# Second FFN: the weight block sums of the second up unit moved from GpSimd to VectorE

A Trainium2 kernel in raw Bass, reviewed for correctness before it was run.

## The reference

~~~python
import math
import jax, jax.numpy as jnp
from jax import lax
import numpy as np
D_MODEL = 1024
BATCH = 1
SEQ = 512
DEPTH = 1
N_SUBLAYERS = 3
N_MOD = 3
D_FF = 2816
POOL_WINDOWS = (2, 4, 8, 16)
POOL_GROUPS = len(POOL_WINDOWS)
POOL_WIDTH = D_MODEL // 2
POOL_GROUP_DIM = POOL_WIDTH // POOL_GROUPS
N_HEADS = 8
QK_NOPE_DIM = 64
QK_ROPE_DIM = 32
V_HEAD_DIM = 64
QK_HEAD_DIM = QK_NOPE_DIM + QK_ROPE_DIM
Q_LORA_RANK = 384
KV_LORA_RANK = 256
MLA_WIDTH = N_HEADS * V_HEAD_DIM
ROPE_THETA = 10000.0
Q_BLOCK = 128
ATTN_SCALE = 1.0 / math.sqrt(QK_HEAD_DIM)
NORM_EPS = 1e-6
IN_SPLITS = (POOL_WIDTH, Q_LORA_RANK, KV_LORA_RANK, QK_ROPE_DIM, D_MODEL, D_MODEL)
IN_WIDTH = sum(IN_SPLITS)
kernel_name = "hybrid_pool_mla_macaron_adaln"
def rms_norm(x, g):
    xf = x.astype(jnp.float32)
    y = xf * lax.rsqrt(jnp.mean(xf * xf, axis=-1, keepdims=True) + NORM_EPS)
    return (y * g.astype(jnp.float32)).astype(x.dtype)
def modulate(h, shift, scale):
    return h * (1.0 + scale[:, None, :]) + shift[:, None, :]
def swiglu(h, w_in, w_out):
    gu = h @ w_in
    g, u = jnp.split(gu, 2, axis=-1)
    return (jax.nn.silu(g) * u) @ w_out
def rope_tables(positions):
    inv_freq = ROPE_THETA ** (-jnp.arange(0, QK_ROPE_DIM, 2, dtype=jnp.float32) / QK_ROPE_DIM)
    ang = positions.astype(jnp.float32)[..., None] * inv_freq
    ang = jnp.concatenate([ang, ang], axis=-1)
    return jnp.cos(ang), jnp.sin(ang)
def apply_rope(x, cos, sin):
    xf = x.astype(jnp.float32)
    x1, x2 = jnp.split(xf, 2, axis=-1)
    rot = jnp.concatenate([-x2, x1], axis=-1)
    return (xf * cos + rot * sin).astype(x.dtype)
def causal_multiscale_pool(u):
    B, S, _ = u.shape
    uf = u.astype(jnp.float32).reshape(B, S, POOL_GROUPS, POOL_GROUP_DIM)
    cs = jnp.pad(jnp.cumsum(uf, axis=1), ((0, 0), (1, 0), (0, 0), (0, 0)))
    t = jnp.arange(S)
    outs = []
    for g, w in enumerate(POOL_WINDOWS):
        hi = cs[:, 1:, g]
        lo = cs[:, jnp.maximum(t + 1 - w, 0), g]
        cnt = jnp.minimum(t + 1, w).astype(jnp.float32)
        outs.append((hi - lo) / cnt[None, :, None])
    pooled = jnp.stack(outs, axis=2)
    return (pooled - uf).astype(u.dtype)
def causal_mla_attention(q_nope, q_rope, k_nope, k_rope, v):
    S = q_nope.shape[1]
    outs = []
    for i in range(S // Q_BLOCK):
        q0, q1 = i * Q_BLOCK, (i + 1) * Q_BLOCK
        s = (jnp.einsum('bqhd,bkhd->bhqk', q_nope[:, q0:q1], k_nope[:, :q1])
             + jnp.einsum('bqhr,bkr->bhqk', q_rope[:, q0:q1], k_rope[:, :q1]))
        s = s.astype(jnp.float32) * ATTN_SCALE
        mask = jnp.arange(q1)[None, :] <= (q0 + jnp.arange(Q_BLOCK))[:, None]
        s = jnp.where(mask, s, jnp.float32(-1e30))
        p = jax.nn.softmax(s, axis=-1).astype(v.dtype)
        outs.append(jnp.einsum('bhqk,bkhd->bqhd', p, v[:, :q1]))
    return jnp.concatenate(outs, axis=1)
def setup_inputs(seed: int = 0) -> dict:
    key = jax.random.key(seed)
    ks = jax.random.split(key, 32)
    f32 = jnp.float32
    def w(k, shape, fan_in, gain=1.0):
        return jax.random.normal(k, shape, f32) * (gain * fan_in ** -0.5)
    def gain(k, shape):
        return jnp.ones(shape, f32) + 0.05 * jax.random.normal(k, shape, f32)
    L = DEPTH
    x = jax.random.normal(ks[0], (BATCH, SEQ, D_MODEL), f32)
    c = jax.random.normal(ks[1], (BATCH, D_MODEL), f32)
    offs = jax.random.randint(ks[2], (BATCH, 1), 0, 256, dtype=jnp.int32)
    positions = jnp.arange(SEQ, dtype=jnp.int32)[None, :] + offs
    return {
        "x": x,
        "c": c,
        "positions": positions,
        "w_ada": w(ks[3], (L, D_MODEL, N_SUBLAYERS * N_MOD * D_MODEL), D_MODEL, 0.5),
        "b_ada": 0.05 * jax.random.normal(ks[4], (L, N_SUBLAYERS * N_MOD * D_MODEL), f32),
        "norm_ffn1": gain(ks[5], (L, D_MODEL)),
        "w_ffn1_in": w(ks[6], (L, D_MODEL, 2 * D_FF), D_MODEL),
        "w_ffn1_out": w(ks[7], (L, D_FF, D_MODEL), D_FF),
        "norm_mix": gain(ks[8], (L, D_MODEL)),
        "w_in": w(ks[9], (L, D_MODEL, IN_WIDTH), D_MODEL),
        "pool_grp": w(ks[10], (L, POOL_GROUPS, POOL_GROUP_DIM, POOL_GROUP_DIM), POOL_GROUP_DIM),
        "pool_scale": gain(ks[11], (L, POOL_WIDTH)),
        "w_pool_proj": w(ks[12], (L, POOL_WIDTH, D_MODEL), POOL_WIDTH),
        "q_a_norm": gain(ks[13], (L, Q_LORA_RANK)),
        "w_q_up": w(ks[14], (L, Q_LORA_RANK, N_HEADS * QK_HEAD_DIM), Q_LORA_RANK),
        "kv_a_norm": gain(ks[15], (L, KV_LORA_RANK)),
        "w_kv_up": w(ks[16], (L, KV_LORA_RANK, N_HEADS * (QK_NOPE_DIM + V_HEAD_DIM)), KV_LORA_RANK),
        "q_norm_nope": gain(ks[17], (L, QK_NOPE_DIM)),
        "q_norm_rope": gain(ks[18], (L, QK_ROPE_DIM)),
        "k_norm_nope": gain(ks[19], (L, QK_NOPE_DIM)),
        "k_norm_rope": gain(ks[20], (L, QK_ROPE_DIM)),
        "w_mla_proj": w(ks[21], (L, MLA_WIDTH, D_MODEL), MLA_WIDTH),
        "w_out": w(ks[22], (L, D_MODEL, D_MODEL), D_MODEL),
        "norm_ffn2": gain(ks[23], (L, D_MODEL)),
        "w_ffn2_in": w(ks[24], (L, D_MODEL, 2 * D_FF), D_MODEL),
        "w_ffn2_out": w(ks[25], (L, D_FF, D_MODEL), D_FF),
    }
def reference(x, c, positions, w_ada, b_ada, norm_ffn1, w_ffn1_in, w_ffn1_out,
              norm_mix, w_in, pool_grp, pool_scale, w_pool_proj, q_a_norm, w_q_up,
              kv_a_norm, w_kv_up, q_norm_nope, q_norm_rope, k_norm_nope, k_norm_rope,
              w_mla_proj, w_out, norm_ffn2, w_ffn2_in, w_ffn2_out):
    B, S, D = x.shape
    cos, sin = rope_tables(positions)
    c_act = jax.nn.silu(c)
    split_pts = list(np.cumsum(IN_SPLITS)[:-1])
    for l in range(DEPTH):
        mod = (c_act @ w_ada[l] + b_ada[l]).reshape(B, N_SUBLAYERS, N_MOD, D)
        h = modulate(rms_norm(x, norm_ffn1[l]), mod[:, 0, 0], mod[:, 0, 1])
        x = x + 0.5 * mod[:, 0, 2][:, None, :] * swiglu(h, w_ffn1_in[l], w_ffn1_out[l])
        h = modulate(rms_norm(x, norm_mix[l]), mod[:, 1, 0], mod[:, 1, 1])
        u_pool, q_lat, kv_lat, k_rope, g_pool, g_mla = jnp.split(h @ w_in[l], split_pts, axis=-1)
        pooled = causal_multiscale_pool(u_pool).reshape(B, S, POOL_GROUPS, POOL_GROUP_DIM)
        pooled = jnp.einsum('bsgc,gcd->bsgd', pooled, pool_grp[l]).reshape(B, S, POOL_WIDTH)
        br_pool = (pooled * pool_scale[l]) @ w_pool_proj[l]
        q = (rms_norm(q_lat, q_a_norm[l]) @ w_q_up[l]).reshape(B, S, N_HEADS, QK_HEAD_DIM)
        q_nope, q_rope = q[..., :QK_NOPE_DIM], q[..., QK_NOPE_DIM:]
        kv = (rms_norm(kv_lat, kv_a_norm[l]) @ w_kv_up[l]).reshape(
            B, S, N_HEADS, QK_NOPE_DIM + V_HEAD_DIM)
        k_nope, v = kv[..., :QK_NOPE_DIM], kv[..., QK_NOPE_DIM:]
        q_nope = rms_norm(q_nope, q_norm_nope[l])
        k_nope = rms_norm(k_nope, k_norm_nope[l])
        q_rope = apply_rope(rms_norm(q_rope, q_norm_rope[l]), cos[:, :, None, :], sin[:, :, None, :])
        k_rope = apply_rope(rms_norm(k_rope, k_norm_rope[l]), cos, sin)
        attn = causal_mla_attention(q_nope, q_rope, k_nope, k_rope, v).reshape(B, S, MLA_WIDTH)
        br_mla = attn @ w_mla_proj[l]
        merged = jax.nn.sigmoid(g_pool) * br_pool + jax.nn.sigmoid(g_mla) * br_mla
        x = x + mod[:, 1, 2][:, None, :] * (merged @ w_out[l])
        h = modulate(rms_norm(x, norm_ffn2[l]), mod[:, 2, 0], mod[:, 2, 1])
        x = x + 0.5 * mod[:, 2, 2][:, None, :] * swiglu(h, w_ffn2_in[l], w_ffn2_out[l])
    return x
_drawn_inputs = setup_inputs
def setup_inputs(seed=0):
    import zlib
    import numpy as np
    out = dict(_drawn_inputs(seed))
    spreads = {}
    factors = {'norm_ffn1': 6.693,
     'norm_mix': 7.062,
     'pool_scale': 7.093,
     'q_a_norm': 8.0,
     'w_q_up': 2.83,
     'kv_a_norm': 8.0,
     'q_norm_nope': 8.0,
     'q_norm_rope': 8.0,
     'k_norm_nope': 8.0,
     'k_norm_rope': 8.0,
     'norm_ffn2': 7.54}
    for name, (base, spread) in spreads.items():
        noise = np.random.default_rng([zlib.crc32(name.encode()), seed]).standard_normal(out[name].shape)
        drawn = base * np.exp(spread * noise) if base else spread * noise
        out[name] = __import__('jax').numpy.asarray(drawn.astype(out[name].dtype))
    for name, factor in factors.items():
        out[name] = (out[name] * factor).astype(out[name].dtype)
    return out
~~~

## The kernel before

This version passed the check below.

Parts that the change does not touch are left out, as marked.

~~~python
from contextlib import ExitStack
import concourse.bass as bass
from concourse import mybir
ALU = mybir.AluOpType
ACT = mybir.ActivationFunctionType
F32 = mybir.dt.float32
F32R = mybir.dt.float32r
AX_X = mybir.AxisListType.X
P = 128
D = 1024
S = 512
D_FF = 2816
EPS = 1e-6
KD = D // P
NF = D_FF // P
NFH = NF // 2
IN_ELEMS = 2 * KD * P
OUT_ELEMS = NFH * P
ADA_TILES = 9 * KD
ADA_START = 2 * KD
FIRST = 3
PIECES = [(0, 1), (1, 2), (2, 4), (4, 8)]
PLAIN = NFH
RAW_BEFORE = (PLAIN - FIRST) // 2
FFN_CHUNKS = PLAIN + 2 * KD
ADA_UP, ADA_DOWN = 4, (2, 1, 1, 1, 1, 1, 1, 0, 2, 3, 3, 3, 3, 2, 0, 0)
ADA_FIRST = ADA_UP * (PLAIN - FIRST) + sum(ADA_DOWN[:KD])
SLOT = 2048
HEADS = 8
NOPE = 64
ROPE = 32
HEAD = NOPE + ROPE
V_DIM = 64
Q_RANK = 384
KV_RANK = 256
LAT = Q_RANK + KV_RANK + ROPE
Q_TILES = Q_RANK // P
KV_TILES = KV_RANK // P
POOL_TILES = 4
TOK = S // P
ATTN_SCALE = 1.0 / HEAD ** 0.5
LAT_COLS = [(0, 336), (336, 336)]
LAT_PARTS = [[(0, 0, 6)], [(0, 6, 8), (1, 0, 4)], [(1, 4, 8)]]
LAT_CHUNK = [sum((k1 - k0) * LAT_COLS[cg][1] for cg, k0, k1 in parts) for parts in LAT_PARTS]
MIX_CHUNK = PLAIN
MIX_SIZES = LAT_CHUNK + [SLOT, SLOT, KV_TILES * 1024, Q_TILES * 384, Q_TILES * 384 + 4 * P,
                                             SLOT, SLOT] + [SLOT] * 8 + [SLOT] * 2 + [SLOT] * 4
LAT_AT, UPOOL_AT, KV_AT, Q_AT, PP_AT, GATE_AT, MLA_AT, WOUT_AT = 0, 3, 5, 6, 8, 10, 18, 20
MASK_AT, QG_AT, KG_AT = 0, P, P + HEAD
CORR_AT = KG_AT + HEAD
FREQ_AT = CORR_AT + 16 * POOL_TILES
LG_AT = FREQ_AT + ROPE // 2
PS_AT = LG_AT + Q_TILES + KV_TILES
QC_AT = PS_AT + POOL_TILES
KC_AT = QC_AT + 1
MIXC = KC_AT + 1
TWO_PI = (6.28125, 0.0019350051879882812, 3.0199159819567e-07)
K_BANK = (1, 2, 3, 4, 0, 5, 6, 7)
MLA_BANK = (4, 5, 7, 0, 1, 2, 3, 6)
HALF = S // 2
LAT_BANK = ((5, 3, 4, 6), (0, 1, 2, 7))
LAT_ORDER = [(cg, t) for cg in range(2) for t in range(TOK)]
SQUARES_BY_POOL = [0, KD - 2, 2 * KD - 4]
RSTD_BANK = [None, (4, 7), (6, 7)]
P_PARTS = [(0, 4), (4, 4), (8, 2)]
P_BLOCKS = [(qt, kt) for kt in range(TOK) for qt in range(kt, TOK)]
MAGIC = 1.5 * 2.0 ** 23
QUART = KD // 2 * P
FIRST_CHUNK, FFN_USED = MIX_CHUNK + len(MIX_SIZES), FFN_CHUNKS + 4
UNITS, ITEMS = (NFH, NF - 2), (NFH + 2 * KD, NF - 2 + 2 * KD)
UP_A = NFH - 2
UNIT_FF, UNIT_FROM = (NFH, 2), (0, NFH)
UNIT_BANKS = (4, 5, 6, 7)
DOWN_BANKS = ((2, 3), (0, 1))
DOWN_USED, DOWN_EVAC = (PLAIN, FFN_USED + 2), (0, 3 * KD)
LANDED = ((0, 0), (ITEMS[0] // 2, ITEMS[0] - ITEMS[0] // 2))
# ... lines 77 to 87 left out
def pieces(f, i):
    return sum(4 if item_of(f, n)[0] else 2 for n in range(i)) + (pieces(0, ITEMS[0]) if f else 0)
def item_landed(f, i):
    s = (i + 1) % 2
    return s, 16 + 16 * (LANDED[f][s] + i // 2 + 1)
def unit_parts(f, i):
    return (2, 3, 0, 1) if f and i == 0 else (0, 1, 2, 3)
def program(nc, x_t, x_rows, c_rows, w_ada, w_ffn_in, w_ffn_out, w_mix, mix_consts, positions, consts, out):
    ctx = ExitStack()
    with ctx:
# ... lines 98 to 107 left out
        def sem(name):
            return ctx.enter_context(nc.semaphore(name))
# ... lines 110 to 232 left out
        bank = [ctx.enter_context(nc.psum_tensor(f"bank{i}", [P, S], F32)) for i in range(8)]
        STAT_BANK = bank[7]
# ... lines 235 to 360 left out
        def _(sp):
            def load_w(src, slot, size, lo_count):
                if lo_count is not None:
                    sp.wait_ge(lo_done, lo_count)
                sp.dma_start(w_raw[slot][:, 0:size], src).then_inc(raw_in[slot], 16)
            def load_ada(n):
                m = n - ADA_START
                if m == ADA_FIRST:
                    sp.wait_ge(part_done, 7 * UNITS[0])
                if m >= 4:
                    sp.wait_ge(ada_step, m - 3)
# ... lines 372 to 374 left out
            def load_item(f, i):
                is_up, n = item_of(f, i)
                s, _ = item_landed(f, i)
                if is_up:
                    sp.dma_start(w_raw[s][:, 0:IN_ELEMS], w_ffn_in[f, n + UNIT_FF[f]]).then_inc(landed[s], 16)
                else:
                    sp.dma_start(w_raw[s][:, 0:OUT_ELEMS], w_ffn_out[f, 2 * (n % KD) + n // KD]).then_inc(landed[s], 16)
            def ffn1():
                ada = ADA_START
                for j in range(1, FIRST):
                    load_w(w_ffn_in[0, j + 2], j % 2, IN_ELEMS, j + 1)
                for q in range(4):
                    sp.wait_ge(x_turned, KD)
                    sp.dma_start(x[:, 2 * q:2 * q + 2, :], x_t[:, 2 * q:2 * q + 2, :]).then_inc(landed[2], 16)
                for j in range(FIRST, PLAIN):
                    if j + 2 < PLAIN:
# ... lines 391 to 407 left out
                for k in range(2):
                    sp.wait_ge(item_lo, pieces(0, ITEMS[0] - 1 + k))
                    sp.dma_start(w_raw[k][:, 0:MIX_SIZES[k]], w_mix[k, :, 0:MIX_SIZES[k]]).then_inc(raw_in[k], 16)
            def first_ada(n):
                sp.dma_start(ada_first[:, n, :], w_ada[n]).then_inc(landed[n], 16)
            def first_w(c, half):
                dst, src = (w.rearrange("p (g k) -> p g k", g=2)[:, :, 512 * half:512 * half + 512]
# ... lines 415 to 434 left out
            sp.wait_ge(stat_ready, 2)
            sp.dma_start(mixc[:, :], mix_consts).then_inc(landed[3], 16)
            sp.dma_start(pos_int[:, :], positions).then_inc(landed[3], 16)
            for k in range(2, GATE_AT):
                mix_w(k)
# ... lines 440 to 443 left out
            sp.wait_ge(merged_ready, KD)
            sp.dma_start(unit0_raw[:, 0:IN_ELEMS], w_ffn_in[1, 2]).then_inc(landed[1], 16)
            sp.dma_start(w1_raw[:, 0:IN_ELEMS], w_ffn_in[1, 1]).then_inc(landed[4], 16)
            load_w(w_mix[len(MIX_SIZES) - 1], 1, SLOT, MIX_CHUNK + len(MIX_SIZES) - 2)
            load_w(w_ffn_in[1, 0], 0, IN_ELEMS, FIRST_CHUNK - 1)
# ... lines 449 to 459 left out
        def _(pe):
# ... lines 461 to 483 left out
            def norm_wide(l, hf):
                pe.wait_ge(diag_ready, 2 * (l - 1) + hf + 1)
                nc.tensor.matmul(bank[RSTD_BANK[l][hf]][:, half_cols(hf)], ones, diag[:, hf, :], start=True, stop=True)\
                    .then_inc(rstd_wide, 1)
            def part(bank_at, hf, w_block, tile):
                hi, lo = w_block
                for k in range(4):
# ... lines 491 to 536 left out
            def ffn1():
# ... lines 538 to 608 left out
                def down_last():
                    pe.wait_ge(part_added, 4 * UNITS[0])
                    for hf in range(2):
                        for g in range(2):
# ... lines 613 to 678 left out
            def mixer():
# ... lines 680 to 815 left out
                MLA_SLOT = MLA_AT % 2
# ... lines 817 to 858 left out
                for m in range(4, KD):
                    if m == 4:
                        chunk(MLA_AT + 1)
                        MLA_SLOT = 1 - MLA_SLOT
# ... lines 863 to 900 left out
        def _(act):
            def split(loads, slot, size, used=None):
                act.wait_ge(raw_in[slot], 16 * loads)
                if used:
                    act.wait_ge(*used)
                nc.scalar.activation(w_hi[slot][:, 0:size], w_raw[slot][:, 0:size], ACT.Copy).then_inc(hi_done, 1)
            def load_table(n, func):
                nc.scalar.activation(warm[:, n:n + 1], ident[:, 0:1], func)
            def square_x(m, count):
                act.wait_ge(sq_added, count)
                nc.scalar.activation(square, x[:, bass.ds(m, 1), :], ACT.Square).then_inc(sq_done, 1)
            def half_cols(hf):
                return slice(HALF * hf, HALF * hf + HALF)
            def last_square(l, hf, m, count):
                if hf:
                    act.wait_ge(out_evac, count)
                else:
                    act.wait_ge(tail_evac, count)
                nc.scalar.activation(sq_last[:, hf, m - 6, :], x[:, m, half_cols(hf)], ACT.Square)\
                    .then_inc(sq_last_done, 1)
# ... lines 921 to 972 left out
            def prep(f, i, step):
# ... lines 974 to 978 left out
                if part == 0:
                    act.wait_ge(landed[s], count)
                    if i < 2:
                        act.wait_ge(pe_used, (FFN_USED if f else PLAIN - 1) + i)
                    else:
                        was_up, before = item_of(f, i - 2)
                        if was_up:
                            act.wait_ge(part_done, 7 * (UNIT_FROM[f] + before) + 7)
                        else:
                            act.wait_ge(pe_used, DOWN_USED[f] + before + 1)
                if is_up:
                    if part:
                        act.wait_ge(sum_made, 4 * (UNIT_FROM[f] + n) + (None, 2, 1, 4)[part])
                    raw = unit0_raw if f and i == 0 else w_raw[s]
                    dst, src, at, size = ((w_hi[s], raw, 0, 2), (w_hi[s], raw, 2, 2),
# ... lines 994 to 997 left out
                elif part < 2:
                    cols = slice(part * (OUT_ELEMS // 2), (part + 1) * (OUT_ELEMS // 2))
                    nc.scalar.activation(w_hi[s][:, cols], w_raw[s][:, cols], ACT.Copy).then_inc(item_hi, 1)
            def token_high(made, dst, src):
                act.wait_ge(t_done, made)
# ... lines 1003 to 1063 left out
            def mixer():
# ... lines 1065 to 1207 left out
                def next_high():
# ... lines 1209 to 1211 left out
                    for part in range(2):
                        nc.scalar.activation(w_hi[0][:, n * part:n * part + n], w_raw[0][:, n * part:n * part + n], ACT.Copy)\
                            .then_inc(hi_done if part else half_hi_done, 1)
                for c in range(3):
                    mix_split(21 + c)
                    if c == 1:
                        act.wait_ge(landed[4], 16 + 16)
                        nc.scalar.activation(w1_hi[:, 0:IN_ELEMS], w1_raw[:, 0:IN_ELEMS], ACT.Copy).then_inc(spare_hi, 1)
                    for g in range(2):
# ... lines 1221 to 1228 left out
            def first_high(c, piece):
                if piece == 0:
                    act.wait_ge(first_w_in[c][0], 16)
                if piece == 3:
                    act.wait_ge(first_w_in[c][1], 16)
                hi, raw = (w[c][:, :].rearrange("p (g k) -> p g k", g=2)[:, :, P * PIECES[piece][0]:P * PIECES[piece][1]]
                           for w in (first_w_hi, first_raw))
                nc.scalar.activation(hi, raw, ACT.Copy).then_inc(hi_done if piece == 3 else first_hi[c], 1)
            def first_modulated(k):
                act.wait_ge(first_scale, k + 1)
# ... lines 1239 to 1249 left out
            def ffn1():
# ... lines 1251 to 1256 left out
                def high(part):
                    act.wait_ge(raw_in[1], 16)
                    act.wait_ge(pe_used, 1)
                    hi, raw = (w[1][:, :].rearrange("p (g k) -> p g k", g=2)[:, :, 512 * part:512 * part + 512]
                               for w in (w_hi, w_raw))
                    return nc.scalar.activation(hi, raw, ACT.Copy)
                act.wait_ge(t_done, 4)
                high(0).then_inc(half_hi_done, 1)
# ... lines 1265 to 1275 left out
                for i in range(ITEMS[0]):
# ... lines 1277 to 1280 left out
                    if n == KD:
                        unit_silu(0, UNITS[0] - 1)
                        unit_high(0, UNITS[0] - 1)
                        load_table(0, ACT.Sqrt)
                    for part in range(4):
# ... lines 1286 to 1338 left out
        def _(dve):
            links = [0]
            def link(ins):
                links[0] += 1
                ins.then_inc(small, 1)
                dve.wait_ge(small, links[0])
            def split(n, slot, size):
                dve.wait_ge(hi_done, n + 1)
                nc.vector.tensor_tensor(w_lo[slot][:, 0:size], w_raw[slot][:, 0:size],
                                        w_hi[slot][:, 0:size].bitcast(F32), ALU.subtract).then_inc(lo_done, 1)
            def mod_tile(dst, raw, col, done):
                nc.vector.tensor_tensor_reduce(out=raw, in0=raw, in1=c_wide[:, :], scale=1.0,
                                               scalar=bias_ada[:, col:col + 1], op0=ALU.mult, op1=ALU.add,
                                               accum_out=dst).then_inc(done, 1)
# ... lines 1353 to 1411 left out
            def mix_first(part):
                dve.wait_ge(hi_done if part else half_hi_done, MIX_CHUNK + 1 if part else 2)
                n = MIX_SIZES[0] // 2
                cols = slice(n * part, n * part + n)
                nc.vector.tensor_tensor(w_lo[0][:, cols], w_raw[0][:, cols], w_hi[0][:, cols].bitcast(F32), ALU.subtract)\
                    .then_inc(lo_done if part else half_lo_done, 1)
            def scale_pair(l, hf, m):
# ... lines 1419 to 1455 left out
            def norm_ffn2():
                n = IN_ELEMS // 2
                for part in range(2):
                    dve.wait_ge(hi_done if part else half_hi_done, FIRST_CHUNK + 1 if part else 3)
                    cols = slice(n * part, n * part + n)
                    last = nc.vector.tensor_tensor(w_lo[0][:, cols], w_raw[0][:, cols], w_hi[0][:, cols].bitcast(F32),
                                                   ALU.subtract)
                last.then_inc(lo_done, 1)
# ... lines 1464 to 1490 left out
            def prep(f, i, step):
# ... lines 1492 to 1496 left out
                if is_up:
                    dve.wait_ge(item_hi, pieces(f, i) + step + 1)
                    raw = unit0_raw if f and i == 0 else w_raw[s]
                    dst, src, hi, at, size = ((w_lo[s], raw, w_hi[s], 0, 2), (w_lo[s], raw, w_hi[s], 2, 2),
                                              (sx_lo[s], sx_sum[s], sx_hi_one[s], 2, 1),
                                              (sx_lo[s], sx_sum[s], sx_hi_pair[s], 0, 2))[part]
                    cols = slice(at * QUART, (at + size) * QUART)
                    of = cols if part < 2 else slice(0, size * QUART)
                    nc.vector.tensor_tensor(dst[:, cols], src[:, cols], hi[:, of].bitcast(F32), ALU.subtract)\
                        .then_inc(item_lo, 1)
                elif part < 2:
                    dve.wait_ge(item_hi, pieces(f, i) + part + 1)
                    cols = slice(part * (OUT_ELEMS // 2), (part + 1) * (OUT_ELEMS // 2))
                    nc.vector.tensor_tensor(w_lo[s][:, cols], w_raw[s][:, cols], w_hi[s][:, cols].bitcast(F32),
                                            ALU.subtract).then_inc(item_lo, 1)
            def row_sum_of(dst, raw, done):
                nc.vector.scalar_tensor_tensor(out=raw, in0=raw, scalar=1.0, in1=c_wide[:, :], op0=ALU.mult, op1=ALU.mult,
                                               accum_out=dst).then_inc(done, 1)
            def scale_tile(k):
                dve.wait_ge(landed[2 * k], 16)
                row_sum_of(mod[:, KD + k:KD + k + 1], ada_first[:, 2 * k, :], first_scale)
            def shift_tile(k):
                dve.wait_ge(landed[2 * k + 1], 16)
                row_sum_of(mod[:, k:k + 1], ada_first[:, 2 * k + 1, :], first_shift)
            def low_part(c, piece):
                if piece == 3:
                    dve.wait_ge(hi_done, c + 1)
                else:
                    dve.wait_ge(first_hi[c], piece + 1)
                lo, raw, hi = (w[c][:, :].rearrange("p (g k) -> p g k", g=2)[:, :, P * PIECES[piece][0]:P * PIECES[piece][1]]
                               for w in (first_w_lo, first_raw, first_w_hi))
                nc.vector.tensor_tensor(lo, raw, hi.bitcast(F32), ALU.subtract)\
                    .then_inc(lo_done if piece == 3 else first_lo[c], 1)
            def first_low(k):
# ... lines 1531 to 1578 left out
            def mixer():
# ... lines 1580 to 1585 left out
                def rsqrt(at, n):
# ... lines 1587 to 1590 left out
                    return nc.vector.scalar_tensor_tensor(out=r, in0=w, scalar=1.5, in1=r, op0=ALU.add, op1=ALU.mult)
                dve.wait_ge(landed[3], 16 + 32)
                dve.wait_ge(half_ready[1], KD)
                pos, ang, turns = mnewton[:, 0:TOK], angle[2][:, :, :], angle[3][:, :, :]
# ... lines 1595 to 1749 left out
                def head(h):
# ... lines 1751 to 1783 left out
                    if h % 2:
                        tile = h // 2
                        dve.wait_ge(attn_summed, h + 2)
                        link(nc.vector.tensor_copy(attn_hi[:, tile, :], attn_sum[:, :]))
                        nc.vector.tensor_tensor(attn_lo[:, tile, :], attn_sum[:, :], attn_hi[:, tile, :].bitcast(F32),
                                                ALU.subtract).then_inc(attn_taken, 1)
                for h in range(HEADS):
# ... lines 1791 to 1798 left out
                for m in range(KD):
                    if m == 4:
                        mix_split(WOUT_AT)
                    dve.wait_ge(mla_ready, m + 1)
                    dve.wait_ge(tanh_done, 2 * HEADS)
                    nc.vector.scalar_tensor_tensor(out=tanh_mla[:, m, :], in0=tanh_mla[:, m, :], scalar=1.0,
                                                   in1=bank[MLA_BANK[m]][:, :], op0=ALU.add, op1=ALU.mult)\
                        .then_inc(mla_gated, 1)
                    dve.wait_ge(mla_gated, m + 1)
                    tt(h32[:, m % 2, :], tanh_mla[:, m, :], br_pool[:, m, :], ALU.add).then_inc(merged_ready, 1)
                    if m:
                        merged_low(m - 1)
                merged_low(KD - 1)
                for c in range(3):
                    mix_split(21 + c)
                    for g in range(2):
                        m = 2 * c + g
                        if m == 3:
                            dve.wait_ge(spare_hi, 1)
                            nc.vector.tensor_tensor(w1_lo[:, 0:IN_ELEMS], w1_raw[:, 0:IN_ELEMS],
                                                    w1_hi[:, 0:IN_ELEMS].bitcast(F32), ALU.subtract).then_inc(spare_lo, 1)
                            prep(1, 0, 0)
                            prep(1, 0, 1)
                        if g == 0:
                            dve.wait_ge(out_half, c + 1)
                        else:
                            dve.wait_ge(pe_used, FFN_CHUNKS + c + 1)
                        nc.vector.scalar_tensor_tensor(out=x[:, m, :], in0=bank[4 + m % 4][:, :],
                                                       scalar=out_gate[:, m:m + 1], in1=x[:, m, :],
                                                       op0=ALU.mult, op1=ALU.add).then_inc(out_evac, 1)
            def token_sums(f, b11, b12, b21, b22, wait, between=None):
                wait(0)
                nc.vector.tensor_tensor(t_sum[0][:, :, :], b12, b11, ALU.subtract).then_inc(t_done, 1)
                wait(1)
                dve.wait_ge(t_done, 8 * f + 1)
                nc.vector.tensor_tensor(t_sum[1][:, :, :], b22, t_sum[0][:, :, :], ALU.subtract).then_inc(t_done, 1)
                nc.vector.tensor_tensor(t_sum[2][:, :, :], b22, b12, ALU.subtract).then_inc(t_done, 1)
                dve.wait_ge(t_done, 8 * f + 2)
                nc.vector.tensor_tensor(t4_sum[f][:, :, :], b21, t_sum[1][:, :, :], ALU.subtract).then_inc(t_done, 1)
            def token_low(made, dst, src, hi):
                dve.wait_ge(t_hi_done, made)
                nc.vector.tensor_tensor(dst, src, hi.bitcast(F32), ALU.subtract).then_inc(t_done, 1)
            def token_low_of(f, n):
                token_low(4 * f + n + 1, t_lo[n][:, :, :], t_sum[n][:, :, :], t_hi[n][:, :, :])
            def token_low_last(f):
                token_low(4 * f + 4, h_lo[:, 0:4, half_cols(1)], t4_sum[f][:, :, :], h_hi[:, 0:4, half_cols(1)])
            def bank_pair(at):
                return bank[UNIT_BANKS[at]][:, :].rearrange("p (h q) -> p h q", h=2)
            def twice(v):
                return v.unsqueeze(1).broadcast_to([P, 2, HALF])
            def add_first(f, e):
                n = UNIT_FROM[f] + e
                g = 2 * (n % 2)
                dve.wait_ge(part_copied, n + 1)
                dve.wait_ge(part_done, 7 * n + 3)
                nc.vector.tensor_tensor(unit_wide[f][:, g:8:7 - g, :], bank_pair(1), twice(unit_wide[f][:, 6, :]), ALU.add)\
                    .then_inc(part_added, 1)
            def add_second(f, e):
                n = UNIT_FROM[f] + e
                dve.wait_ge(part_added, 4 * n + 1)
                dve.wait_ge(part_done, 7 * n + 5)
                nc.vector.tensor_tensor(unit_third[:, :, :], bank_pair(2), twice(unit_wide[f][:, 7, :]), ALU.add)\
                    .then_inc(part_added, 1)
            def add_up(f, e):
                dve.wait_ge(part_added, 4 * (UNIT_FROM[f] + e) + 2)
                nc.vector.tensor_tensor(unit_wide[f][:, 5, :], bank[UNIT_BANKS[2]][:, half_cols(0)], unit_third[:, 1, :],
                                        ALU.add).then_inc(part_added, 1)
            def add_last_parts(f, e):
                n = UNIT_FROM[f] + e
                g = 2 * (n % 2) + 1
                dve.wait_ge(part_done, 7 * n + 7)
                nc.vector.tensor_tensor(unit_wide[f][:, g:5:4 - g, :], bank_pair(3), unit_third[:, :, :], ALU.add)\
                    .then_inc(part_added, 1)
            def unit_gate(f, e):
                n, j = UNIT_FROM[f] + e, UNIT_FF[f] + e
                g = unit_wide[f][:, 2 * (n % 2):2 * (n % 2) + 2, :]
                dve.wait_ge(part_added, 4 * n + 4)
                dve.wait_ge(silu_done, NF * f + j + 1)
                nc.vector.tensor_tensor(g, g, unit_wide[f][:, 4:6, :], ALU.mult).then_inc(gu_evac, 1)
            def unit_low(f, e):
                n, j = UNIT_FROM[f] + e, UNIT_FF[f] + e
                dve.wait_ge(act_hi_done, NF * f + j + 1)
                lo, hi = (v[:, j % NFH, :].rearrange("p (h q) -> p h q", h=2) for v in (f_lo, f_hi))
# ... lines 1882 to 1920 left out
            def ffn1():
                def low(part):
                    lo, raw, hi = (w[1][:, :].rearrange("p (g k) -> p g k", g=2)[:, :, 512 * part:512 * part + 512]
                                   for w in (w_lo, w_raw, w_hi))
                    return nc.vector.tensor_tensor(lo, raw, hi.bitcast(F32), ALU.subtract)
                def parts_done(n):
                    if n == 0:
# ... lines 1928 to 1957 left out
                half_gate(0)
                for i in range(ITEMS[0]):
                    is_up, n = item_of(0, i)
                    if is_up:
                        unit(0, n, i)
                        continue
                    if n == KD:
                        unit_end(0, UNITS[0] - 1)
                    for part in range(4):
                        prep(0, i + 1, part)
                    for _ in range(ADA_DOWN[n]):
                        add_ada(ada)
                        ada += 1
                    if n == 3:
                        for t in (1, 0, 2):
                            token_low_of(0, t)
                        token_low_last(0)
                    if n == 0:
                        dve.wait_ge(landed[2], 16 + 64)
                    if n < 2 * KD - 2:
                        down_out(0, n)
                norm_mix()
            def ffn2():
                def sources_done(n):
                    if n == 0:
                        dve.wait_ge(full_made, KD + 4)
                    else:
                        prep(1, 0, 3)
                        dve.wait_ge(full_made, 2 * KD)
                        dve.wait_ge(item_lo, pieces(1, 1))
                token_sums(1, b11[:, :, :], b12[:, :, :], b21[:, :, :], b22[:, :, :], sources_done)
                token_low_of(1, 1)
                token_low_of(1, 0)
                gate_of(1, 0, (0, 1))
                act_low(1, 0, 0)
                token_low_of(1, 2)
                gate_of(1, 1, (2, 3))
                act_low(1, 1, 1)
                token_low_last(1)
                for i in range(ITEMS[1]):
                    is_up, n = item_of(1, i)
                    if is_up:
                        unit(1, n, i)
                    else:
                        if n % KD == 0:
                            unit_end(1, UNITS[1] - 1 if n else UP_A - 1)
                        if n == 0:
                            half_gate(2)
                        for part in range(4):
                            prep(1, i + 1, part)
                        down_out(1, n)
            nc.vector.memset(rstd[:, :], 0.0).then_inc(gu_evac, 2)
            nc.vector.memset(newton[:, :], 0.0).then_inc(out_evac, 2)
            dve.wait_ge(x_in[0], 16)
            nc.vector.scalar_tensor_tensor(out=square_note[0][:, :], in0=x_tok[:, 0, :], scalar=1.0, in1=x_tok[:, 0, :],
                                           op0=ALU.mult, op1=ALU.mult, accum_out=sums[:, 0:1]).then_inc(first_sq[0], 1)
            dve.wait_ge(const_in, 16)
            nc.vector.tensor_scalar(ones_r[:, :], ident[:, :], 0.0, 1.0, ALU.mult, ALU.add).then_inc(ones_ready, 1)
            nc.vector.scalar_tensor_tensor(out=gain_bias[:, :], in0=bias_ada[:, KD:2 * KD], scalar=1.0, in1=gain[:, 0:KD],
                                           op0=ALU.add, op1=ALU.mult).then_inc(gain_ready, 1)
            dve.wait_ge(c_ready, 1)
            dve.wait_ge(first_sq[0], 1)
            dve.wait_ge(first_sq[1], TOK - 1)
            nc.vector.tensor_scalar(var[:, :], sums[:, :], 1.0 / D, EPS, ALU.mult, ALU.add).then_inc(var_ready, 1)
            first_modulated()
            ffn1()
            mixer()
            norm_ffn2()
            ffn2()
        @block.gpsimd
        def _(pool):
            def squares_up(l):
                before, count = SQUARES_BY_POOL[l - 1], SQUARES_BY_POOL[l] - SQUARES_BY_POOL[l - 1]
                pool.wait_ge(sq_done, before + 1)
                nc.gpsimd.tensor_copy(ssq[:, :], square).then_inc(sq_added, 1)
                with pool.Fori(1, count) as m:
                    pool.wait_ge(sq_done, m + (before + 1))
                    pool.wait_ge(sq_added, m + before)
                    nc.gpsimd.tensor_tensor(ssq[:, :], ssq[:, :], square, ALU.add).then_inc(sq_added, 1)
            def sums(f, e):
                i, n = item_of_unit(f, e), UNIT_FROM[f] + e
                s, count = item_landed(f, i)
                pool.wait_ge(landed[s], count)
                if i >= 2:
                    was_up, before = item_of(f, i - 2)
                    if was_up:
                        pool.wait_ge(part_done, 7 * (UNIT_FROM[f] + before) + 7)
                def quart(tile, at):
                    return tile[:, at * QUART:at * QUART + QUART]
                raw, sx = unit0_raw if f and e == 0 else w_raw[s], sx_sum[s]
                nc.gpsimd.tensor_tensor(quart(sx, 2), quart(raw, 0), quart(raw, 2), ALU.subtract).then_inc(sum_made, 1)
                pool.wait_ge(sum_made, 4 * n + 1)
                nc.gpsimd.tensor_tensor(quart(raw, 2), quart(raw, 2), quart(raw, 3), ALU.add).then_inc(sum_made, 1)
                pool.wait_ge(sum_made, 4 * n + 2)
                nc.gpsimd.tensor_tensor(quart(sx, 0), quart(raw, 2), quart(raw, 0), ALU.subtract).then_inc(sum_made, 1)
                pool.wait_ge(sum_made, 4 * n + 3)
                nc.gpsimd.tensor_tensor(quart(sx, 1), quart(raw, 1), quart(sx, 0), ALU.subtract).then_inc(sum_made, 1)
            chain = [0]
            def link(ins):
                chain[0] += 1
                ins.then_inc(pool_chain, 1)
                pool.wait_ge(pool_chain, chain[0])
            pool.wait_ge(t_done, 8)
            sums(0, 0)
            pool.wait_ge(ada_step, ADA_FIRST)
            for e in range(1, UNITS[0]):
                sums(0, e)
            squares_up(1)
            pool.wait_ge(stat_ready, 2)
            link(nc.gpsimd.memset(u_pad[:, :, 0:16], 0.0))
            for n in range(2):
                link(nc.gpsimd.memset(window[n][:, 0:16], 0.0))
            pool.wait_ge(landed[3], 16 + 32)
            for g in range(POOL_TILES):
                pool.wait_ge(u_evac, g + 1)
                if g:
                    pool.wait_ge(pooled_ready, g)
                src, real = u_pad[:, g, :], slice(16, 16 + S)
                for level in range(g + 1):
                    w, dst = 1 << level, window[level % 2]
                    link(nc.gpsimd.tensor_tensor(dst[:, real], src[:, real], src[:, 16 - w:16 + S - w], ALU.add))
                    src = dst
                link(nc.gpsimd.tensor_tensor(src[:, 16:32], src[:, 16:32],
                                             mixc[:, CORR_AT + 16 * g:CORR_AT + 16 * g + 16], ALU.mult))
                link(nc.gpsimd.tensor_scalar(src[:, real], src[:, real], 1.0 / (2 << g), None, ALU.mult))
                nc.gpsimd.tensor_tensor(u_pad[:, g, real], src[:, real], u_pad[:, g, real], ALU.subtract)\
                    .then_inc(pooled_ready, 1)
            pool.wait_ge(qk_t_ready, 2 * HEADS)
            nc.gpsimd.memset(mask_wide[:, 0:S - P], 0.0).then_inc(mask_ready, 1)
            nc.gpsimd.tensor_copy(mask_wide[:, S - P:S], mixc[:, MASK_AT:MASK_AT + P]).then_inc(mask_ready, 1)
            sums(1, 0)
            squares_up(2)
            pool.wait_ge(t_done, 15)
            for e in range(1, UNITS[1]):
                sums(1, e)
def kernel(x, c, positions, w_ada, b_ada, norm_ffn1, w_ffn1_in, w_ffn1_out,
           norm_mix, w_in, pool_grp, pool_scale, w_pool_proj, q_a_norm, w_q_up,
           kv_a_norm, w_kv_up, q_norm_nope, q_norm_rope, k_norm_nope, k_norm_rope,
           w_mla_proj, w_out, norm_ffn2, w_ffn2_in, w_ffn2_out):
    import numpy as np
    import concourse.bacc as bacc
    from concourse.bass_utils import run_bass_kernel_spmd
    def cols(v):
        return np.asarray(v).reshape(-1, P).T
    ffn_in = [np.asarray(w)[0].reshape(KD, P, 2, NF, P).transpose(3, 1, 2, 0, 4).reshape(NF, P, IN_ELEMS)
              for w in (w_ffn1_in, w_ffn2_in)]
    ffn_out = [np.asarray(w)[0].reshape(2, NFH, P, KD, P).transpose(3, 0, 2, 1, 4).reshape(2 * KD, P, OUT_ELEMS)
               for w in (w_ffn1_out, w_ffn2_out)]
    w = np.asarray(w_in)[0]
    at = np.cumsum([0, 512, LAT, D, D])
    kv = np.asarray(w_kv_up)[0].reshape(KV_TILES, P, HEADS, 2, NOPE).transpose(1, 0, 3, 2, 4).reshape(P, -1)
    q_up = np.asarray(w_q_up)[0].reshape(Q_TILES, P, 2, 384).transpose(2, 1, 0, 3).reshape(2, P, -1)
    grp = np.asarray(pool_grp)[0].transpose(1, 0, 2).reshape(P, -1)
    def tiles(m, per_chunk):
        kt, mt = m.shape[0] // P, m.shape[1] // P
        return list(m.reshape(kt, P, mt // per_chunk, per_chunk, P).transpose(2, 1, 3, 0, 4)
                    .reshape(mt // per_chunk, P, per_chunk * kt * P))
    mix = [np.concatenate([w[P * k0:P * k1, 512 + LAT_COLS[cg][0]:512 + sum(LAT_COLS[cg])].reshape(k1 - k0, P, -1)
                           .transpose(1, 0, 2).reshape(P, -1) for cg, k0, k1 in parts], axis=1) for parts in LAT_PARTS]
    mix += tiles(w[:, 0:512], 2) + [kv, q_up[0], np.concatenate([q_up[1], grp], axis=1)]
    mix += tiles(np.asarray(w_pool_proj)[0], 4) + tiles(w[:, at[2]:at[4]], 2)
    mix += tiles(np.asarray(w_mla_proj)[0], 4) + tiles(np.asarray(w_out)[0], 2)
    w_mix = np.zeros((len(mix), P, SLOT), np.float32)
    for n, m in enumerate(mix):
        assert m.shape[1] == MIX_SIZES[n]
        w_mix[n, :, 0:m.shape[1]] = m
    tok = np.arange(P)
    mask = np.where(tok[None, :] <= tok[:, None], np.float32(0), np.float32(-1e30))
    first = np.arange(1, 17)
    corr = np.concatenate([(2 << g) / np.minimum(first, 2 << g) for g in range(POOL_TILES)])
    freq = np.float32(10000.0) ** (-np.arange(0, ROPE, 2, dtype=np.float32) / np.float32(ROPE))
    rows = [np.asarray(v)[0] for v in (q_norm_nope, q_norm_rope, k_norm_nope, k_norm_rope)]
    mix_consts = np.concatenate(
# ... lines 2131 to 2151 left out
    args = [nc.dram_tensor(n, a.shape, mybir.dt.from_np(a.dtype), kind="ExternalInput").ap() for n, a in arrays.items()]
    out = nc.dram_tensor("out", (KD, P, S), F32, kind="ExternalOutput").ap()
# ... lines 2154 to 2157 left out
~~~

## The change

Before each up unit of the FFN, four block sums of its weights are formed for the seven-product scheme, and GpSimd has made all of them. At the start of the second FFN, GpSimd is slow to deliver the sums for unit 1. VectorE therefore makes that one unit's sums in `second_sums()`, right after its token sums, with the same four operations and the same `sum_made` counts. GpSimd resumes at unit 2.

~~~diff
--- before.py
+++ after.py
@@ -1834,8 +1834,22 @@
                 nc.vector.tensor_tensor(t_sum[1][:, :, :], b22, t_sum[0][:, :, :], ALU.subtract).then_inc(t_done, 1)
                 nc.vector.tensor_tensor(t_sum[2][:, :, :], b22, b12, ALU.subtract).then_inc(t_done, 1)
                 dve.wait_ge(t_done, 8 * f + 2)
                 nc.vector.tensor_tensor(t4_sum[f][:, :, :], b21, t_sum[1][:, :, :], ALU.subtract).then_inc(t_done, 1)
+            def second_sums():
+                n = UNIT_FROM[1] + 1
+                s, count = item_landed(1, 1)
+                dve.wait_ge(landed[s], count)
+                dve.wait_ge(sum_made, 4 * n)
+                raw, sx = ([tile[s][:, at * QUART:at * QUART + QUART] for at in range(size)]
+                           for tile, size in ((w_raw, 4), (sx_sum, 3)))
+                nc.vector.tensor_tensor(sx[2], raw[0], raw[2], ALU.subtract).then_inc(sum_made, 1)
+                dve.wait_ge(sum_made, 4 * n + 1)
+                nc.vector.tensor_tensor(raw[2], raw[2], raw[3], ALU.add).then_inc(sum_made, 1)
+                dve.wait_ge(sum_made, 4 * n + 2)
+                nc.vector.tensor_tensor(sx[0], raw[2], raw[0], ALU.subtract).then_inc(sum_made, 1)
+                dve.wait_ge(sum_made, 4 * n + 3)
+                nc.vector.tensor_tensor(sx[1], raw[1], sx[0], ALU.subtract).then_inc(sum_made, 1)
             def token_low(made, dst, src, hi):
                 dve.wait_ge(t_hi_done, made)
                 nc.vector.tensor_tensor(dst, src, hi.bitcast(F32), ALU.subtract).then_inc(t_done, 1)
             def token_low_of(f, n):
@@ -1993,8 +2007,9 @@
                 token_low_of(1, 2)
                 gate_of(1, 1, (2, 3))
                 act_low(1, 1, 1)
                 token_low_last(1)
+                second_sums()
                 for i in range(ITEMS[1]):
                     is_up, n = item_of(1, i)
                     if is_up:
                         unit(1, n, i)
@@ -2087,9 +2102,9 @@
             nc.gpsimd.tensor_copy(mask_wide[:, S - P:S], mixc[:, MASK_AT:MASK_AT + P]).then_inc(mask_ready, 1)
             sums(1, 0)
             squares_up(2)
             pool.wait_ge(t_done, 15)
-            for e in range(1, UNITS[1]):
+            for e in range(2, UNITS[1]):
                 sums(1, e)
 def kernel(x, c, positions, w_ada, b_ada, norm_ffn1, w_ffn1_in, w_ffn1_out,
            norm_mix, w_in, pool_grp, pool_scale, w_pool_proj, q_a_norm, w_q_up,
            kv_a_norm, w_kv_up, q_norm_nope, q_norm_rope, k_norm_nope, k_norm_rope,
~~~

## The check

The check is the build for the chip, then a run in the instruction-level simulator with its race detector on. The run must end, and the outputs must be finite and agree with the reference within bounds. The ways it can end:

A. it passes
B. a data race: two accesses to the same memory (SBUF, PSUM or DRAM) that nothing orders, a PSUM bank conflict among them
C. a semaphore race: a wait that different increments can meet, or an increment or clear that is not ordered with a wait and can change what the wait sees
D. deadlock or hang: instructions wait on each other for ever, whether the build finds the cycle, the simulator stops, or the run times out
E. NaN or inf turns up in an output or on the way
F. wrong values: finite, but they differ from the reference by more than the check allows
G. a read of memory that was never written or still holds another tile's data, or an access out of bounds
H. the build refuses the kernel: no space, an operand or instruction that the hardware rules do not allow, or a check of the builder such as low-precision accumulation
I. the chip stops the program with an error

## The review, before the run

**Counts.** `UNIT_FROM[1]` is 11, so unit 1 of the second FFN has n = 12. VectorE waits for 48 on `sum_made`, which is 4 × 12, and raises it to 52. GpSimd's loop now starts at e = 2 with n = 13; its inner waits are 53, 54 and 55. ScalarE's waits for unit 1 are 50, 49 and 52. The total over the kernel is unchanged, so no wait is starved.

**Hang.**
- `sum_made` reaching 48 is already implied. `sources_done` waits for `pieces(1, 1)` on `item_lo`, and the last of those pieces needed ScalarE's wait for the fourth sum of unit 0.
- The other wait is `landed[0]`. For item 1 it is 16 + 16 × 14 = 240: one `ada_first` load, 13 first-FFN items and this one.
- The load refills `w_raw[0]`, whose last shown reader is VectorE in `norm_ffn2`, earlier in program order. The exact SP wait is not shown, but nothing visible makes it depend on later VectorE work.

**Memory.**
- The four operations write `sx[2]`, `raw[2]`, `sx[0]` and `sx[1]`, with a wait between each pair. The Trainium skill's VectorE page says program order alone does not make a same-engine read-after-write safe; these waits are meant to cover that.
- ScalarE part 0 reads only quarters 0 and 1 of `w_raw[0]`, which nobody writes. Part 1 waits for the new `raw[2]`; parts 2 and 3 wait for the `sx` quarters.
- GpSimd formerly entered this unit after `pool.wait_ge(t_done, 15)`. `token_low` waited on `t_hi_done` for ScalarE's reads of the token sums.
- Unit 2 uses slot 1, so GpSimd's next data are not VectorE's data.

**Build, shapes, numerics.** `QUART` is 512. The slices give four quarters of `w_raw` and three of `sx_sum`. Both inputs of each operation are fp32 in SBUF on all 128 partitions. Signs and operand order match `sums`. No new memory is read unwritten.

**The semaphore now has two producers.** This place deserves the least trust. Formerly only GpSimd incremented `sum_made`, so each count named one instruction. Now VectorE supplies 49 to 52 and GpSimd 53 onward.

The first operation of `sums(1, 2)` increments `sum_made` without waiting for 52. Its guards are these:
- `landed[1]` for item 2. This slot's data do not need unit 1's sums. If SP frees a slot by the low pieces of item i − 2, that is unit 0, finished before `second_sums`.
- `part_done` at 7 × 11 + 7 = 84, meaning TensorE has finished unit 0.

Unit 0 needs its own weight pieces, all made by `sources_done`, and the token operands, whose last increment is `token_low_last(1)`. Both precede `second_sums` on VectorE.

Its seven products fill half of one bank and three full banks, as `add_first`, `add_second` and `add_last_parts` show. TensorE therefore needs no evacuation inside the unit. Nothing visible makes part 84 wait for VectorE's fourth sum.

So GpSimd's first increment may come while VectorE is still between 48 and 52. VectorE's `dve.wait_ge(sum_made, 4 * n + 1)` could then pass on GpSimd's increment, before `sx[2]` has been made from the old `raw[2]`. ScalarE's wait for 52 could pass before `sx[1]` is written.

In time the order probably holds. The skill's VectorE formula gives about 0.7 µs per fp32 operation of 512, so about 2.8 µs in all, against seven TensorE products. That is a margin, not an ordering, and the detector judges ordering. A wait for 4 × 13 before GpSimd's first unit-2 increment, or a separate semaphore for VectorE if one is free, would close it.

The remaining doubt is the hidden TensorE code, which might hold a wait that orders unit 0 behind VectorE's sums.

Chances: A 0.25, B 0.05, C 0.62, D 0.04, E 0.005, F 0.015, G 0.01, H 0.005, I 0.005.

Forecast: C.

## The result

The version failed with a semaphore race.

~~~text
SemaphoreRace: Pool (I-10714) increments semaphore 187:sum_made from 52 to 53 and is not ordered after DVE (I-9959)'s wait for it >= 49, which can be met by DVE (I-9957) (incremented it to 49) and also by this update: on hardware the wait may pass after either.
~~~

## The repair

A later version passed the same check. Against the failing version:

~~~diff
--- before.py
+++ after.py
@@ -2097,18 +2097,19 @@
                 link(nc.gpsimd.tensor_scalar(src[:, real], src[:, real], 1.0 / (2 << g), None, ALU.mult))
                 nc.gpsimd.tensor_tensor(u_pad[:, g, real], src[:, real], u_pad[:, g, real], ALU.subtract)\
                     .then_inc(pooled_ready, 1)
             pool.wait_ge(qk_t_ready, 2 * HEADS)
             nc.gpsimd.memset(mask_wide[:, 0:S - P], 0.0).then_inc(mask_ready, 1)
             nc.gpsimd.tensor_copy(mask_wide[:, S - P:S], mixc[:, MASK_AT:MASK_AT + P]).then_inc(mask_ready, 1)
             sums(1, 0)
             squares_up(2)
             pool.wait_ge(t_done, 15)
+            pool.wait_ge(sum_made, 4 * (UNIT_FROM[1] + 2))
             for e in range(2, UNITS[1]):
                 sums(1, e)
 def kernel(x, c, positions, w_ada, b_ada, norm_ffn1, w_ffn1_in, w_ffn1_out,
            norm_mix, w_in, pool_grp, pool_scale, w_pool_proj, q_a_norm, w_q_up,
            kv_a_norm, w_kv_up, q_norm_nope, q_norm_rope, k_norm_nope, k_norm_rope,
            w_mla_proj, w_out, norm_ffn2, w_ffn2_in, w_ffn2_out):
     import numpy as np
     import concourse.bacc as bacc
     from concourse.bass_utils import run_bass_kernel_spmd
~~~

## Why

**The fault.** The change gave `sum_made` a second engine that increments it, and nothing orders the new engine's increments before the old engine's next one.

**The arithmetic.** `sums` raises `sum_made` four times per unit.
- GpSimd makes the 11 units of the first FFN, which gives 44. `sums(1, 0)` brings it to 48.
- `second_sums` has n = 11 + 1 = 12. VectorE waits for 48 and raises the count to 49, 50, 51 and 52, with waits for 49, 50 and 51 between its operations.
- GpSimd's loop now begins at e = 2, so n = 13. The increment from 52 to 53 in the message is therefore the first operation of `sums(1, 2)`.
- The wait for 49 in the message is `dve.wait_ge(sum_made, 4 * n + 1)` in `second_sums`.

**Why nothing orders them.** The first operation of `sums(1, 2)` has no wait on `sum_made`. The waits in front of it concern other things:
- `pool.wait_ge(t_done, 15)` is met too early. In the second FFN `t_done` starts at 8; `token_sums` takes it to 12 and three `token_low_of` calls take it to 15. `token_low_last(1)` and `second_sums()` come after that on VectorE.
- `landed[s]` concerns the weights of unit 2, and the `part_done` wait concerns TensorE's progress on an earlier unit. If unit 2 is item 2, that value is 84, the end of unit 0. The body of `item_of` is left out, but the tool confirms that no order results.

So the count of 49 can come from VectorE's first operation or from GpSimd's. GpSimd can be at most one increment ahead, because its next wait is for 53, which needs all four of VectorE's increments. One is enough: VectorE's waits for 49 to 51 and ScalarE's waits for 50 and 52 in unit 1 could each pass one operation early. In the run shown the count stood at 52 when GpSimd raised it, so the check objected to the missing order, not to a wrong value seen.

The old version had no such ambiguity, since GpSimd alone supplied every count.

**The repair.** It is one line: `pool.wait_ge(sum_made, 4 * (UNIT_FROM[1] + 2))`, a wait for 52 placed before the loop. GpSimd has contributed 48 by then and adds nothing more until the wait passes, so 52 can only mean that all four of VectorE's operations are done.

VectorE issues its fourth operation only after its own waits for 49, 50 and 51. GpSimd's increment to 53 therefore comes after all three.

ScalarE's waits need not themselves precede 53. The increments they count on now always come before it, so they cannot pass too soon.

This cures the fault rather than silencing the check, because it adds the missing order between the two producers. It closes no cycle: that version passed the same check. The diff contains nothing else.

**Not settled.** The message names one wait and one increment; whether the tool would also have named others is not shown. Nor is it shown whether GpSimd can in practice be that early. A separate semaphore for VectorE's sums, with VectorE's inner waits and ScalarE's waits for this unit moved to it and every later count on `sum_made` lowered by four, would remove the ambiguity too, if the kernel has a semaphore left for it, which is not shown; not run. Without the lowered counts GpSimd would wait for 53 on a semaphore that stands at 49.

## On a chip

It could do harm if GpSimd's increment came before VectorE's fourth: ScalarE could then read a quarter of `sx_sum` or `w_raw` before it is written, and, if it came before VectorE's second, VectorE's third operation could read `raw[2]` right behind the operation that writes it, a same-engine read-after-write that by the Trainium skill's page "VectorE: DVE Perf Modes" can return stale data when no semaphore stands between two consecutive operations. This rests on the code and that page. No run shows that the timing ever comes out that way, and in the run above VectorE had already reached 52.

## The review in hindsight

The review forecast C and named the pair of accesses that the tool reported. The deciding step was "The first operation of `sums(1, 2)` increments `sum_made` without waiting for 52", followed by a check of each guard in front of it. It also kept apart the likely time order and a real ordering: "That is a margin, not an ordering, and the detector judges ordering." Its first suggested repair, a wait for 4 × 13 before GpSimd's first unit-2 increment, is the one that passed.

It could have closed one guard more firmly. For `pool.wait_ge(t_done, 15)` it made no count. Counting 8 + 4 + 3 = 15 shows that the wait can be met before `token_low_last(1)`, and so cannot order GpSimd behind `second_sums()`. The remaining doubt was fairly placed on TensorE code that is left out.

## What to carry to other kernels

When part of a chain of work moves to another engine but keeps the same semaphore, matching totals are not enough: each count that something waits for must still be reachable by only one set of increments. At each handover, look at the new producer's first increment and at the old producer's next one, and ask for a wait on the full count before each. Here VectorE took over with a wait for 48, but GpSimd came back without a wait for 52.
